# A change to a kernel

A Trainium2 kernel in Tile. Each change is traced through the code before it is run; then its result is given, and at the end why.

## The inputs

From the reference program:

~~~python
D_MODEL = 1024
BATCH = 1
SEQ = 1024
DEPTH = 1
HEAD_DIM = 64
D_ATTN = D_MODEL // 2
D_RWKV = D_MODEL - D_ATTN
D_MIX = D_ATTN + D_RWKV
N_ATTN_HEADS = D_ATTN // HEAD_DIM
N_RWKV_HEADS = D_RWKV // HEAD_DIM
DILATED_BRANCHES = ((128, 1), (512, 4), (2048, 16))
Q_BLOCK = 128
LORA_DECAY = 32
LORA_AAA = 32
LORA_MV = 32
LORA_GATE = 96
D_FF = 4 * D_MODEL
NORM_EPS = 1e-6
GN_EPS = 64e-5
N_SHIFT = 3 * D_RWKV + LORA_DECAY + LORA_AAA + LORA_GATE
N_COLS_FIRST = 3 * D_ATTN + N_SHIFT
N_COLS_REST = N_COLS_FIRST + LORA_MV
kernel_name = "hybrid_dilated_attn_rwkv7_sandwich"
_drawn_inputs = setup_inputs
def setup_inputs(seed: int = 0) -> dict:
    key = jax.random.key(seed)
    ks = iter(jax.random.split(key, 40))
    f32 = jnp.float32
    nrm = lambda shape, scale: jax.random.normal(next(ks), shape, f32) * scale
    gain = lambda shape: 1.0 + nrm(shape, 0.05)
    L1 = DEPTH - 1
    return {
        "x": nrm((BATCH, SEQ, D_MODEL), 1.0),
        "norm_mix_pre": gain((DEPTH, D_MODEL)),
        "norm_mix_post": gain((DEPTH, D_MODEL)),
        "norm_ffn_pre": gain((DEPTH, D_MODEL)),
        "norm_ffn_post": gain((DEPTH, D_MODEL)),
        "w_in_first": nrm((D_MODEL, N_COLS_FIRST), D_MODEL ** -0.5),
        "w_in_rest": nrm((L1, D_MODEL, N_COLS_REST), D_MODEL ** -0.5),
        "mu_shift": jax.random.uniform(next(ks), (DEPTH, N_SHIFT), f32),
        "mu_shift_mv": jax.random.uniform(next(ks), (L1, LORA_MV), f32),
        "attn_out_gain": gain((DEPTH, D_ATTN)),
        "decay_w0": jax.random.uniform(next(ks), (DEPTH, D_RWKV), f32, -5.0, 0.0),
        "decay_up": nrm((DEPTH, LORA_DECAY, D_RWKV), 0.5 * LORA_DECAY ** -0.5),
        "aaa_a0": nrm((DEPTH, D_RWKV), 0.1),
        "aaa_up": nrm((DEPTH, LORA_AAA, D_RWKV), 0.5 * LORA_AAA ** -0.5),
        "mv_v0": nrm((L1, D_RWKV), 0.5),
        "mv_up": nrm((L1, LORA_MV, D_RWKV), 0.5 * LORA_MV ** -0.5),
        "gate_up": nrm((DEPTH, LORA_GATE, D_RWKV), LORA_GATE ** -0.5),
        "k_k": 0.85 + nrm((DEPTH, D_RWKV), 0.1),
        "k_a": 1.0 + nrm((DEPTH, D_RWKV), 0.1),
        "r_k": nrm((DEPTH, N_RWKV_HEADS, HEAD_DIM), 0.1),
        "gn_w": gain((DEPTH, D_RWKV)),
        "gn_b": nrm((DEPTH, D_RWKV), 0.02),
        "w_out": nrm((DEPTH, D_MIX, D_MODEL), D_MIX ** -0.5),
        "w_ffn_up": nrm((DEPTH, D_MODEL, D_FF), D_MODEL ** -0.5),
        "w_ffn_down": nrm((DEPTH, D_FF, D_MODEL), D_FF ** -0.5),
    }
def setup_inputs(seed=0):
    import zlib
    import numpy as np
    out = dict(_drawn_inputs(seed))
    spreads = {}
    factors = {'decay_up': 5.252, 'aaa_a0': 3.836, 'gn_w': 3.302, 'gn_b': 8.0}
    for name, (base, spread) in spreads.items():
        noise = np.random.default_rng([zlib.crc32(name.encode()), seed]).standard_normal(out[name].shape)
        drawn = base * np.exp(spread * noise) if base else spread * noise
        out[name] = __import__('jax').numpy.asarray(drawn.astype(out[name].dtype))
    for name, factor in factors.items():
        out[name] = (out[name] * factor).astype(out[name].dtype)
    return out
~~~

## The kernel

This version passes the check below. Parts that the changes do not touch are left out, as marked.

~~~python
import math
import numpy as np
import concourse.bass as bass
import concourse.tile as tile
from concourse import mybir
F32 = mybir.dt.float32
F32R = mybir.dt.float32r
I32 = mybir.dt.int32
AF = mybir.ActivationFunctionType
OP = mybir.AluOpType
AX = mybir.AxisListType
PSUM = bass.MemoryType.PSUM
DRAM = bass.MemoryType.DRAM
P = 128
S = 1024
D = 1024
# ... lines 17 to 27 left out
PRI = (300, 600, 3500, 2500)
PC_GPRE, PC_GFFN, PC_GATT, PC_MU, PC_MUL = 0, 8, 16, 20, 32
PC_W0, PC_A0, PC_KK, PC_KA, PC_RK, PC_N = 34, 38, 42, 46, 50, 54
CC_ID, CC_BONE, CC_MASK, CC_MK32, CC_MN, CC_N = 0, 128, 130, 258, 322, 386
def hybrid_kernel(tc, x, par, cst, strip, win, wup_lora, gup, gnwb, grow, wout, wup, wdown, out, dbg=None):
    nc = tc.nc
    PE, V, A, G = nc.tensor, nc.vector, nc.scalar, nc.gpsimd
    dbg = dbg or {}
    def mm(o, lhsT, rhs, start=True, stop=True):
        return PE.matmul(o, lhsT, rhs, start=start, stop=stop, skip_group_check=True)
# ... lines 38 to 41 left out
    with (
        tc.tile_pool(name="const", bufs=1) as cp,
        tc.tile_pool(name="stage", bufs=2) as stg,
        tc.tile_pool(name="small", bufs=2) as sm,
        tc.tile_pool(name="psum", bufs=2, space=PSUM) as ps,
        tc.tile_pool(name="dram", bufs=1, space=DRAM) as dp,
    ):
        c = cp.tile([P, CC_N], F32, name="cst")
        pr = cp.tile([P, PC_N], F32, name="par")
        ident = c[:, CC_ID:CC_ID + 128]
        bone = c[:, CC_BONE:CC_BONE + 2]
        mask = c[:, CC_MASK:CC_MASK + 128].rearrange("p (a t) -> p a t", a=2)
        def rsqrt(y, xin, n, nm, tg=""):
            p = xin.shape[0]
            ti = sm.tile([P, 64], I32, name=f"rsi_{nm}", tag="rsi" + tg)[:p, :n]
            m = sm.tile([P, 64], F32, name=f"rsm_{nm}", tag="rsm" + tg)[:p, :n]
            V.tensor_scalar(ti, xin.bitcast(I32), 1, None, op0=OP.logical_shift_right)
            V.tensor_scalar(y.bitcast(I32), ti, -1, MAGIC, op0=OP.mult, op1=OP.add)
            for _ in range(3):
                V.tensor_tensor(m, y, y, OP.mult)
                V.scalar_tensor_tensor(m, m, -0.5, xin, OP.mult, OP.mult)
                V.scalar_tensor_tensor(y, m, 1.5, y, OP.add, OP.mult)
# ... lines 64 to 79 left out
        t_d = dp.tile([2, 512, S], F32, name="t_d")
        zs_d = dp.tile([24, P, S], F32, name="zs_d")
        ar_d = dp.tile([8, P, 2, 4, P], F32, name="ar_d")
        bk_d = dp.tile([8, P, 2, 4, P], F32, name="bk_d")
        v_d = dp.tile([S, 512], F32, name="v_d")
        vc_d = dp.tile([S, 512], F32, name="vc_d")
        n_d = [dp.tile([32, 4160], F32, name=f"n_d{i}") for i in range(2)]
        z_d = [dp.tile([32, 4160], F32, name=f"z_d{i}") for i in range(2)]
        zp_d = dp.tile([8, 64, 2, 4, 2, 64], F32, name="zp_d")
        left = tc.tile_pool(name="hT", bufs=1)
        hpool = left.__enter__()
        hT = hpool.tile([P, 2, KB, S], F32R, name="hT", tag="big")
        ev_ctx = tc.tile_pool(name="ev", bufs=2)
        evp = ev_ctx.__enter__()
        def gcopy(dst, src):
            G.tensor_scalar(dst, src, 1.0, 0.0, op0=OP.mult, op1=OP.add)
        def load_w(src, nm):
            raw = stg.tile([P, KB, P], F32, name=f"wr_{nm}", tag="wr")
            nc.sync.dma_start(raw, src)
            hi = stg.tile([P, KB, P], F32R, name=f"wh_{nm}", tag="wh")
            lo = stg.tile([P, KB, P], F32R, name=f"wl_{nm}", tag="wl")
            A.activation(hi, raw, AF.Copy)
# ... lines 102 to 109 left out
        def proj(nm, blk, evac):
            raw, hi, lo = load_w(wslab(blk), nm)
            G.tensor_tensor(lo, raw, hi.bitcast(F32), OP.subtract)
# ... lines 113 to 116 left out
        mu1 = cp.tile([P, 14], F32, name="mu1")
        zl = l0.tile([P, S], F32, name="zl")
        z2 = l0.tile([32, S + 1], F32, name="z2")
        with tc.tile_pool(name="xin", bufs=1, side="right") as xp:
# ... lines 121 to 129 left out
            def norm_x(t):
                xt, tt = xs[t], slice(t * P, (t + 1) * P)
                sq = xp.tile([P, D], mybir.dt.bfloat16, name=f"xsq{t}", tag="sq")
                A.activation(sq, xt, AF.Square, accum_out=ss[:, t:t + 1])
# ... lines 134 to 141 left out
                for q in range(2):
# ... lines 143 to 148 left out
                    A.activation(hT[:, 0, qs, tt], pt, AF.Copy)
                    V.tensor_tensor(hT[:, 1, qs, tt], pt, hT[:, 0, qs, tt].bitcast(F32), OP.subtract)
            def shift_evac(dst, pz, hf, mu, mu_1, carry):
                o = hf * 512
                A.activation(dst[:, o:o + 512], pz, AF.Copy, scale=mu_1)
                if hf == 0:
                    V.tensor_scalar(carry, pz[:, 511:512], mu, None, op0=OP.mult)
                else:
                    V.tensor_tensor(dst[:, o:o + 1], dst[:, o:o + 1], carry, OP.add)
                V.scalar_tensor_tensor(dst[:, o + 1:o + 512], pz[:, 0:511], mu, dst[:, o + 1:o + 512], OP.mult, OP.add)
# ... lines 159 to 161 left out
            for hf in range(2):
                pg = ps.tile([P, 512], F32, name=f"gp{hf}", tag="z")
                mm(pg, one, gpre[0:1, hf * 512:hf * 512 + 512])
# ... lines 165 to 167 left out
            G.tensor_tensor(lo1, raw1, hi1.bitcast(F32), OP.subtract)
            load_x(2)
            load_x(3)
            nc.sync.dma_start(pr, par)
# ... lines 172 to 174 left out
            V.tensor_tensor(hi2[:, :, 32:64], raw2[:, :, 32:64], hi2[:, :, 0:32].bitcast(F32), OP.subtract)
# ... lines 176 to 178 left out
            V.tensor_scalar(mu1, pr[:, PC_MU:PC_MU + 14], -1.0, 1.0, op0=OP.mult, op1=OP.add)
            cl = sm.tile([P, 1], F32, name="carl", tag="carry")
            V.memset(z2[:, 0:1], 0.0)
            def low1(hf):
                shift_evac(zl, proj_mm("L1", hf, hi1, lo1), hf, pr[:, PC_MUL:PC_MUL + 1], mu1[:, 12:13], cl)
            def low2(hf):
                pz = ps.tile([P, 512], F32, name=f"z_L2_{hf}", tag="z")
                ts = slice(hf * 512, hf * 512 + 512)
                for k in range(KB):
                    for q in range(2):
                        mm(pz, hi2[:, k, :], hT[:, q, k, ts], k == 0 and q == 0, k == KB - 1 and q == 1)
                zt = xp.tile([32, 512], F32, name=f"zt{hf}", tag="zt")
                A.activation(zt, pz[32:64, :], AF.Copy)
                V.tensor_tensor(z2[:, 1 + hf * 512:513 + hf * 512], pz[0:32, :], zt, OP.add)
# ... lines 193 to 199 left out
            shift_evac(zl, pz, 0, pr[:, PC_MUL:PC_MUL + 1], mu1[:, 12:13], cl)
# ... lines 201 to 205 left out
            scanm = l0.tile([P, S], F32, name="scanm")
            G.memset(scanm, 1.0)
            G.memset(scanm[:, 0:S:64], 0.0)
# ... lines 209 to 222 left out
            V.tensor_tensor(LU[64:128], lur[64:128], luh[64:128].bitcast(F32), OP.subtract)
            V.tensor_tensor(gl, gr, gh.bitcast(F32), OP.subtract)
            zero = l0.tile([P, 520], F32, name="zero")
            G.memset(zero, 0.0)
            for i in range(2):
                for q in range(2):
                    nc.sync.dma_start(z_d[i][16 * q:16 * q + 16].rearrange("p (a b) -> (p a) b", b=520), zero)
            low1(1)
            TW = l0.tile([P, S], F32R, name="TW")
            TA = l0.tile([P, S], F32R, name="TA")
            th = l0.tile([32, S], F32, name="th")
            xa0 = l0.tile([32, S], F32, name="xa0")
            A.activation(th, zl[0:32], AF.Tanh)
            V.tensor_copy(xa0, zl[32:64])
            for dst, src in ((TW, th), (TA, xa0)):
                for r in (0, 64):
                    A.activation(dst[r:r + 32], src, AF.Copy)
                for r in (32, 96):
                    V.tensor_tensor(dst[r:r + 32], src, dst[0:32].bitcast(F32), OP.subtract)
            low2(1)
        w0h = cp.tile([P, 8], F32, name="w0h")
        V.tensor_scalar(w0h, pr[:, PC_W0:PC_W0 + 8], 0.5, None, op0=OP.mult)
        ka2 = cp.tile([P, 8], F32, name="ka2")
        V.tensor_scalar(ka2[:, 0:4], pr[:, PC_KA:PC_KA + 4], 0.5, None, op0=OP.mult)
        V.tensor_scalar(ka2[:, 4:8], pr[:, PC_KA:PC_KA + 4], -0.5, 1.0, op0=OP.mult, op1=OP.add)
        maskn = c[:, CC_MN:CC_MN + 64]
        mk32 = cp.tile([P, 64], I32, name="mk32")
        V.tensor_copy(mk32, c[:, CC_MK32:CC_MK32 + 64])
# ... lines 251 to 256 stand in the diff
                    for hf in range(2):
                        pw = ps.tile([P, 512], F32, name=f"pw_{b}_{q}_{hf}", tag="w")
                        mm(pw, LU[:, q, b * P:(b + 1) * P], T_[:, hf * 512:hf * 512 + 512])
                        A.activation(tl2[:, hf * 512:hf * 512 + 512], pw, AF.Tanh, scale=0.5, bias=w0h[:, 4 * q + b:4 * q + b + 1])
                    if q == 0:
                        G.tensor_scalar(tl2, tl2, 1.0, 1.0, op0=OP.mult, op1=OP.add)
                        cm = lp.tile([P, S], F32, name=f"cm{b}", tag="cm")
# ... lines 264 to 283 stand in the diff
                mm3(pg, sgh[:, tt], sgl[:, tt], gh, gl, True, True)
# ... lines 285 to 291 stand in the diff
        def d_blk(d):
            v = d[0:32]
            return bass.AP(tensor=v.tensor, offset=v.offset, ap=[[1040, P], [64, 16], [1, 16]])
        R = {}
        own = (slice(0, 64), slice(64, 128))
        lo, hi = own
        fl = lambda ap: ap.rearrange("p a t -> p (a t)")
        c8 = lambda ap: ap.rearrange("p (c t) -> p c t", t=64)
        bc = lambda ap, n: ap.unsqueeze(2).to_broadcast([ap.shape[0], ap.shape[1], n])
        def t5(name, tag, bufs=1):
# ... lines 302 to 327 stand in the diff
                V.tensor_copy(c8(nb), bc(n2[:, 8 * f:8 * f + 8], 64))
                for t in range(4):
                    PE.transpose(pn[f][:, t * P:(t + 1) * P], nb[:, t * P:(t + 1) * P], ident)
            AB = []
            for f in range(2):
                k_, cum, tha, r_ = T[f]
                Pt = R["p"].tile([P, 8, 65], F32, name=f"P{p}_{f}", tag="P")
                G.memset(Pt[:, :, 0:1], 1.0)
                A.activation(Pt[:, :, 1:65], c8(cum), AF.Exp, scale=-DECAY)
                A.activation(cum, cum, AF.Exp, scale=DECAY)
                for h in range(2):
# ... lines 339 to 362 stand in the diff
                    for h in range(2):
                        mm(pN[own[h], cc], bk[own[h], cc, 0, :], ar[own[h], cc, 0, :])
                V.tensor_tensor(N[:, 8 * f:8 * f + 8], pN, maskn.unsqueeze(1).to_broadcast([P, 8, 64]), OP.mult)
# ... lines 366 to 380 stand in the diff
            G.memset(Zt, 0.0)
            Zf, Gf = fl(Zt), fl(Gt)
            G.memset(Zf[:, 0:256:17], 1.0)
            V.tensor_copy(Zf[:, 1:255:17], Gf[:, 1:255:17])
            tmp = R["p"].tile([P, 256], F32, name=f"tmp{p}", tag="tmp")
            for i in range(13, -1, -1):
                nj, nk = 14 - i, 15 - i
                t = tmp[:, :nj * nk].rearrange("p (j k) -> p j k", j=nj)
                V.tensor_tensor(t, Gt[:, i, i + 1:].unsqueeze(1).to_broadcast([P, nj, nk]),
# ... lines 390 to 401 stand in the diff
                for cc in range(8):
                    for h in (0, 64):
                        mm(pu[h:h + 64, cc], N[h:h + 64, 8 * f + cc], X[h:h + 64, 8 * f + cc])
                A.activation(W[:, fs], pu, AF.Copy)
            yield 2.4, 1.5
            for f in range(2):
                fs = slice(8 * f, 8 * f + 8)
                pu = bank(f"qu2_{p}_{f}", "bc"[f])
                for cc in range(8):
                    for h in (0, 64):
                        mm(pu[h:h + 64, cc], W[h:h + 64, 8 * f + cc], Z[h:h + 64, 8 * f + cc])
                V.copy_predicated(Z[:, fs], mk32.unsqueeze(1).to_broadcast([P, 8, 64]), pu)
            V.transpose(fl(X), fl(Z))
            yield 2.4, 4.0
            pu = bank(f"qu3_{p}", "b", (P, 16, 32))
            for cc in range(16):
                for h in (0, 64):
                    mm(pu[h + 32:h + 64, cc], N[h:h + 32, cc, 32:64], X[h:h + 32, cc, 0:32])
            for h in (0, 64):
                A.activation(W[h + 32:h + 64, :, 0:32], pu[h + 32:h + 64], AF.Copy)
            yield 1.4, 1.8
            pu = bank(f"qu4_{p}", "c", (P, 16, 32))
            for cc in range(16):
                for h in (0, 64):
                    mm(pu[h:h + 32, cc], W[h + 32:h + 64, cc, 0:32], Z[h + 32:h + 64, cc, 32:64])
            for h in (0, 64):
                A.activation(Z[h:h + 32, :, 32:64], pu[h:h + 32], AF.Copy)
            for h in range(2):
                for c_ in range(2):
                    nc.sync.dma_start(zp_d[:, :, c_, p, h, :].rearrange("n r m -> r n m"), Z[own[h], c_::2])
            yield 1.4, 5.0
        def unit_ab(n, st):
            sm2 = lambda t: t.rearrange("p s m -> p (s m)")
            ar = R["p"].tile([P, 2, 4, 2, 64], F32, name=f"AR{n}", tag="AR")
            k3 = R["p"].tile([P, 2, 4, 2, 64], F32, name=f"K3{n}", tag="K3")
            fm = lambda t: t.rearrange("p c q s m -> p (c q s m)")
            nc.sync.dma_start(fm(ar), ar_d[n].rearrange("n c q m -> n (c q m)"))
            nc.sync.dma_start(fm(k3), bk_d[n].rearrange("n c q m -> n (c q m)"))
            T1 = R["p"].tile([P, 2, 4, 2, 2, 64], F32, name=f"T1_{n}", tag="T1", bufs=2)
            T2 = R["TR"][n % 2]
            Zp = R["p"].tile([64, 16, 64], F32, name=f"Zp{n}", tag="Zq", bufs=2)
            nc.sync.dma_start(fl(Zp), zp_d[n].rearrange("r c q h m -> r (c q h m)"))
            for c_ in range(2):
                pp = [bank(f"p{h}_{n}_{c_}", "w", (P, 4, 2, 64), 2) for h in range(2)]
                for q in range(4):
                    for h in range(2):
                        mm(pp[h][:, q], sm2(k3[own[h], c_, q]), sm2(ar[own[h], c_, q]))
                for h in range(2):
                    V.tensor_tensor(T1[:, c_, :, h], pp[h], mask.unsqueeze(1).to_broadcast([P, 4, 2, 64]), OP.mult)
                if c_ == 0:
                    pt = [bank(f"ptk{h}_{n}", "ab"[h]) for h in range(2)]
                    for cq in range(8):
                        for h in range(2):
                            PE.transpose(pt[h][:, cq], sm2(k3[own[h], cq // 4, cq % 4]), ident[own[h], own[h]])
                    for h in range(2):
                        A.activation(T2[:, :, :, h, 0, :].rearrange("p c q m -> p (c q) m"), pt[h], AF.Copy)
                    yield 1.7, 2.5
            flat = lambda t: t.rearrange("p c q h s m -> p (c q h) s m")
            A.activation(flat(T2[lo])[:, :, 1, :], flat(T1[lo])[:, :, 1, :], AF.Copy)
            for h in range(2):
                nc.sync.dma_start(T1[lo, :, :, h].rearrange("p c q s m -> p (c q) (s m)"),
                                  ar_d[n, own[h]].rearrange("n c q m -> n (c q) m"))
            st[n] = (T1, T2, Zp)
            yield 0.9, 6.0
        def unit_c(n, st, HVs):
            T1, T2, Zp = st.pop(n)
            if n == 0:
                HVs[0] = new_HV(0)
                G.memset(HVs[0][lo, 0], 0.0)
            if n < 7:
                HVs[n + 1] = new_HV(n + 1)
            HV = HVs.pop(n)
            VU = R["p"].tile([P, 2, 8, 64], F32, name=f"VU{n}", tag="VU")
            Y = t5(f"Y{n}", "Y", 2)
            for c_ in range(2):
                tt = slice(n * P + 64 * c_, n * P + 64 * c_ + 64)
                nc.sync.dma_start(fl(VU[hi, c_]), vc_d[tt, :])
            for c_ in range(2):
                O = bank(f"O{n}_{c_}", "c")
                for i in range(8):
                    for s_ in range(2):
                        mm(O[own[s_], i], T1[:, c_, i // 2, i % 2, s_, :], HV[:, c_, i], i == 0, False)
                Rt = R["p"].tile([64, 8, 64], F32, name=f"Rt{n}_{c_}", tag="Rt", bufs=2)
                A.activation(Rt, O[lo], AF.Copy)
                HX = R["p"].tile([64, 8, 64], F32, name=f"HX{n}_{c_}", tag="HX")
                G.tensor_tensor(HX, HV[lo, c_], Rt, OP.subtract)
                yield 1.2, 1.3
                U = bank(f"U{n}_{c_}", "y", (P, 4, 2, 64))
                for i in range(8):
                    mm(U[own[i % 2], i // 2, 0], Zp[:, 8 * c_ + i], Rt[:, i])
                for h in range(2):
                    A.activation(VU[lo, c_, h::2], U[own[h], :, 0], AF.Copy, scale=-0.5)
                yield 0.6, 1.6
                for i in range(8):
                    for s_ in range(2):
                        mm(O[own[s_], i], T2[:, c_, i // 2, i % 2, s_, :], VU[:, c_, i], False, True)
                A.activation(c8(Y)[own[c_]], O[hi], AF.Copy)
                if n < 7 or c_ == 0:
                    dst = HV[lo, 1] if c_ == 0 else HVs[n + 1][lo, 0]
                    V.tensor_tensor(HX, O[lo], HX, OP.add)
                    V.tensor_tensor(dst, HX, bc(R["PcL"][:, 2 * n + c_].rearrange("p q h -> p (q h)"), 64), OP.mult)
                if c_ == 0:
                    yield 1.2, 3.0
            ts = slice(n * P, (n + 1) * P)
            ysq = t5(f"ysq{n}", "ysq")
            A.activation(ysq, Y, AF.Square)
            vr = sm.tile([P, 8], F32, name=f"vr{n}", tag="vr")
            rs = sm.tile([P, 8], F32, name=f"rs{n}", tag="rs")
            V.tensor_reduce(vr, c8(ysq), axis=AX.X, op=OP.add)
            V.tensor_scalar(vr, vr, 1.0 / DH, GN_EPS, op0=OP.mult, op1=OP.add)
            rsqrt(rs, vr, 8, f"gn{n}", "g")
            bv, gg = t5(f"bv{n}", "bv"), t5(f"gg{n}", "gg")
            nc.sync.dma_start(bv, v_d[ts, :])
            nc.sync.dma_start(gg, g_d[ts, :])
            V.tensor_tensor(c8(bv), c8(bv), bc(R["BON"][:, n].rearrange("p q h -> p (q h)"), 64), OP.mult)
            G.tensor_tensor(bv, bv, R["gwb"][:, 1], OP.add)
            V.tensor_tensor(c8(Y), c8(Y), bc(rs, 64), OP.mult)
            G.tensor_tensor(Y, Y, R["gwb"][:, 0], OP.mult)
            V.tensor_tensor(Y, Y, bv, OP.add)
            G.tensor_tensor(Y, Y, gg, OP.mult)
            nc.sync.dma_start(r_d[ts, :], Y)
            yield 1.2, 3.0
        def new_HV(n):
            HV = R["p"].tile([P, 2, 8, 64], F32, name=f"HV{n}", tag="HV", bufs=2)
            for c_ in range(2):
                tt = slice(n * P + 64 * c_, n * P + 64 * c_ + 64)
                nc.sync.dma_start(fl(HV[hi, c_]), vc_d[tt, :])
            return HV
        def v_out(p, hf, zt_):
            pv = bank(f"pv{p}_{hf}", "y")
            for t in range(4):
                PE.transpose(fl(pv[:, 2 * t:2 * t + 2]), zt_[:, t * P:(t + 1) * P], ident)
            mv = sm.tile([P, 8], F32, name=f"mv{p}_{hf}", tag="mv")
            V.tensor_reduce(mv, pv, axis=AX.X, op=OP.add)
# ... lines 536 to 538 left out
            A.activation(c8(vt), pv, AF.Copy)
            V.tensor_tensor(c8(vc), pv, bc(mv, 64), OP.subtract)
            for d, src in ((v_d, vt), (vc_d, vc)):
                nc.sync.dma_start(d[hf * 512:hf * 512 + 512, p * P:(p + 1) * P].rearrange("(t q) m -> q t m", q=P),
                                  src.rearrange("p (t m) -> p t m", t=4))
        def proj_spill(nm, i, shift):
            last = [None]
            def ev(hf, pz):
                zt_ = evp.tile([P, 512], F32, name=f"ev_{nm}_{hf}", tag="ev", bufs=3)
                if shift:
# ... lines 549 to 554 left out
                    A.activation(zb[:, 1:513], pz, AF.Copy, scale=pr[:, PC_MU + i:PC_MU + i + 1])
                    A.activation(zt_, pz, AF.Copy, scale=mu1[:, i:i + 1])
                    G.tensor_tensor(zt_, zt_, zb[:, 0:512], OP.add)
                else:
                    A.activation(zt_, pz, AF.Copy)
                if 8 <= i < 12:
                    v_out(i - 8, hf, zt_)
                else:
                    nc.sync.dma_start(zs_d[i, :, hf * 512:hf * 512 + 512], zt_)
            return ev
        def slabs(todo, done):
            nxt = None
            while todo:
                nm, i, shift = todo.pop(0)
                raw, hi_, lo_ = nxt or load_w(wslab(2 + i), nm)
                if not nxt:
                    G.tensor_tensor(lo_, raw, hi_.bitcast(F32), OP.subtract)
                nxt = None
                if todo:
                    nxt = load_w(wslab(2 + todo[0][1]), todo[0][0])
                    G.tensor_tensor(nxt[2], nxt[0], nxt[1].bitcast(F32), OP.subtract)
                ev = proj_spill(nm, i, shift)
                for hf in range(2):
                    pz = ps.tile([P, 512], F32, name=f"z_{nm}_{hf}", tag="z")
                    ts = slice(hf * 512, hf * 512 + 512)
                    for k in range(KB):
                        mm3(pz, hi_[:, k, :], lo_[:, k, :], hT[:, 0, k, ts], hT[:, 1, k, ts], k == 0, k == KB - 1)
                        if k % 3 == 1:
                            yield 2.0 if k > 1 else 1.4
                    ev(hf, pz)
                done.add(nm)
                yield 0.7
        def drive(todo, jobs):
            now, done, live = 0.0, {}, []
            zdone = set()
            z = slabs(todo, zdone)
            jobs = list(jobs)
            while jobs or live:
                for nm in zdone:
                    done.setdefault(nm, now)
                for j in list(jobs):
                    if all(x in done for x in j[2]):
                        jobs.remove(j)
                        live.append([max([done[x] for x in j[2]] + [0.0]) + j[3], j, None])
                live.sort(key=lambda e: order[e[1][0]])
                for e in live:
                    if e[0] <= now:
                        if e[2] is None:
                            e[2] = e[1][1]()
                        with tc.high_priority(offset=e[1][4]):
                            got = next(e[2], None)
                        if got is None:
                            done[e[1][0]] = now
                            live.remove(e)
# ... lines 609 to 614 stand in the diff
                    now = now + step if step is not None else min(e[0] for e in live)
            return z
        def open_units():
            lp_ctx.__exit__(None, None, None)
            l0_ctx.__exit__(None, None, None)
            R["ctx"] = tc.tile_pool(name="rwkv", bufs=1, side="right")
            R["p"] = R["ctx"].__enter__()
            R["PcL"] = R["p"].tile([64, 16, 4, 2], F32, name="PcL")
            R["BON"] = R["p"].tile([P, 8, 4, 2], F32, name="BON")
            R["gwb"] = R["p"].tile([P, 2, 512], F32, name="gwb")
            for q in range(2):
                nc.sync.dma_start(R["gwb"][:, q], gnwb[q:q + 1, :].to_broadcast([P, 512]))
            R["TR"] = [R["p"].tile([P, 2, 4, 2, 2, 64], F32, name=f"TR{i}") for i in range(2)]
            for i in range(2):
                G.memset(R["TR"][i][hi].rearrange("p c q h s m -> p (c q h) s m")[:, :, 1, :], 0.0)
            yield 0.0, 0.0
# ... lines 631 to 645 stand in the diff
        R["ctx"].__exit__(None, None, None)
        ev_ctx.__exit__(None, None, None)
        ev_ctx = tc.tile_pool(name="ev2", bufs=2)
        evp = ev_ctx.__enter__()
        w2_ctx = tc.tile_pool(name="w2", bufs=4, side="right")
        w2p = w2_ctx.__enter__()
        at_ctx = tc.tile_pool(name="attn", bufs=2, side="right")
        ap_ = at_ctx.__enter__()
        stripT = ap_.tile([P, S], F32, name="stripT", bufs=1)
        nc.sync.dma_start(stripT, strip)
        def attn_pair(p):
            QS, KH, KL = [], [], []
            for h in range(2):
                qr = ap_.tile([P, S], F32, name=f"qr{p}_{h}", tag="raw")
                for d in range(2):
                    nc.sync.dma_start(qr[own[d]], zs_d[12 + p, h * 64:h * 64 + 64, :])
                qs = ap_.tile([P, S], F32R, name=f"qs{p}_{h}", tag="qs")
                G.tensor_scalar(qs, qr, -0.125, 0.0, op0=OP.mult, op1=OP.add)
                V.scalar_tensor_tensor(qs[64:128], qr[64:128], -0.125, qs[64:128].bitcast(F32), OP.mult, OP.subtract)
                QS.append(qs)
            for h in range(2):
                kr = ap_.tile([P, S], F32, name=f"kr{p}_{h}", tag="raw")
                for d in range(2):
                    nc.sync.dma_start(kr[own[d]], zs_d[16 + p, h * 64:h * 64 + 64, :])
                kh = ap_.tile([P, S], F32R, name=f"kh{p}_{h}", tag="kh")
                kl = ap_.tile([P, S], F32R, name=f"kl{p}_{h}", tag="kl")
                gcopy(kh, kr)
                V.tensor_tensor(kl, kr, kh.bitcast(F32), OP.subtract)
                KH.append(kh)
                KL.append(kl)
            vT = ap_.tile([P, S], F32, name=f"vT{p}", tag="raw")
            nc.sync.dma_start(vT, zs_d[20 + p])
            Vt = ap_.tile([P, 8, P], F32, name=f"Vt{p}", tag="Vt", bufs=1)
            for q in range(2):
# ... lines 680 to 682 left out
                A.activation(Vt[:, 4 * q:4 * q + 4, :], pt, AF.Copy)
            den = sm.tile([P, 8, 2], F32, name=f"den{p}", tag="den")
            rden = sm.tile([P, 8, 2], F32, name=f"rden{p}", tag="rden")
            pend = []
            def av(po, i, ii, PTs):
                for j in range(i + 1):
                    for h in range(2):
                        mm(po[own[h], ii], Vt[:, j, h * 64:h * 64 + 64], PTs[h][:, j], j == 0, j == i)
            for qg in range(2):
                po = ps.tile([P, 4, P], F32, name=f"po{p}_{qg}", tag="b", bufs=1)
                for ii in range(4):
# ... lines 694 to 696 left out
                    for h in range(2):
                        Sx = ap_.tile([P, S], F32, name=f"S{p}_{i}_{h}", tag="Sx", bufs=3)
                        mn = sm.tile([P, 2], F32, name=f"mn{p}_{i}_{h}", tag="mn", bufs=4)
                        nbk = 1 if w <= 512 else 2
                        for k in range(nbk):
                            lo, hi = 512 * k, min(w, 512 * k + 512)
                            pS = ps.tile([P, 512], F32, name=f"pS{p}_{i}_{h}_{k}", tag="w")
                            for q in range(2):
                                mm(pS[:, :hi - lo], QS[h][:, i * P:(i + 1) * P], (KH, KL)[q][h][:, lo:hi], q == 0, q == 1)
                            so = S - w + lo
                            V.tensor_tensor_reduce(Sx[:, lo:hi], pS[:, :hi - lo], stripT[:, so:so + hi - lo], 1.0,
                                                   3e38 if k == 0 else mn[:, 0:1], OP.add, OP.min,
                                                   accum_out=mn[:, k:k + 1])
                        A.activation(Sx[:, :w], Sx[:, :w], AF.Exp, scale=-1.0, bias=mn[:, nbk - 1:nbk],
                                     accum_out=den[:, i, h:h + 1])
                        PT = ap_.tile([P, 8, P], F32, name=f"PT{p}_{i}_{h}", tag="PT", bufs=4)
                        for k in range(nbk):
# ... lines 714 to 717 left out
                            if k == 0:
                                A.activation(PT[:, 0:nb_], pt[:, 0:nb_], AF.Copy)
                            else:
                                V.tensor_copy(PT[:, 4:4 + nb_], pt[:, 0:nb_])
                        PTs.append(PT)
                    pend.append((i, ii, PTs))
                    if ii > 0:
                        av(po, *pend.pop(0))
                av(po, *pend.pop(0))
                oT = ap_.tile([P, 4, P], F32, name=f"oT{p}_{qg}", tag="oT", bufs=1)
                A.activation(oT, po, AF.Copy)
# ... lines 729 to 738 left out
        def load_wo(k, pool, tag):
            raw = stg.tile([P, D], F32, name=f"wo{k}", tag="wr")
            nc.sync.dma_start(raw, wout[k * P:(k + 1) * P, :])
            w = WO[k] = pool.tile([P, 2, D], F32R, name=f"WO{k}", tag=tag, bufs=4)
            if k < 4:
                ga = pr[:, PC_GATT + k:PC_GATT + k + 1]
                A.activation(w[:, 0], raw, AF.Copy, scale=ga)
                V.scalar_tensor_tensor(w[:, 1], raw, ga, w[:, 0].bitcast(F32), OP.mult, OP.subtract)
            else:
                A.activation(w[:, 0], raw, AF.Copy)
                G.tensor_tensor(w[:, 1], raw, w[:, 0].bitcast(F32), OP.subtract)
        for p in range(3):
            with tc.high_priority(offset=PRI[3]):
# ... lines 752 to 760 left out
        if "R" in dbg:
            nc.sync.dma_start(dbg["R"], r_d)
# ... lines 763 to 772 left out
        def half_t(t, m, g, tag):
# ... lines 774 to 776 left out
            mx = stg.tile([P, 2, 4, P], F32R, name=f"mx{g}{t}", tag="wh" if g == "r" else "wl")
            A.activation(mx[:, 0], pt, AF.Copy)
            V.tensor_tensor(mx[:, 1], pt, mx[:, 0].bitcast(F32), OP.subtract)
# ... lines 780 to 784 left out
        def half_a(t, tag):
# ... lines 786 to 789 left out
            A.activation(ja, m, AF.Square, accum_out=s_)
            V.tensor_scalar(s_, s_, 1.0 / 512, NORM_EPS, op0=OP.mult, op1=OP.add)
            rsqrt(sa[:, 1, t:t + 1], s_, 1, f"a{t}", "wa")
# ... lines 793 to 800 left out
        def mix_x1(t, pm, y=None):
# ... lines 802 to 804 left out
            st = sm.tile([P, 8], F32, name=f"st{t}", tag="st", bufs=4)
            jm = mp.tile([P, 512], BF, name=f"jm{t}", tag="jm", bufs=1)
            if y is None:
                y = mp.tile([P, D], F32, name=f"y{t}", tag="y")
                src = pm
            else:
                src = [y[:, n * 512:n * 512 + 512] for n in range(2)]
                for n in range(2):
                    V.tensor_tensor(src[n], src[n], pm[n], OP.add)
# ... lines 814 to 896 left out
        with tc.tile_pool(name="ffn", bufs=1) as fp:
# ... lines 898 to 900 left out
            for fb in range(NFB):
# ... lines 902 to 917 left out
                    wr = stg.tile([P, D], F32, name=f"wd{cb}", tag="wr")
# ... lines 919 to 923 left out
                for t in range(8):
                    tt = slice(t * P, (t + 1) * P)
                    for n in range(2):
# ... lines 927 to 934 left out
                        if fb == NFB - 1:
                            if n == 0:
                                xt = stg.tile([P, D], F32, name=f"xf{t}", tag="wr")
                                nc.sync.dma_start(xt, x_d[tt, :])
                                st = sm.tile([P, 8], F32, name=f"sf{t}", tag="st", bufs=4)
# ... lines 940 to 998 left out
def kernel(**inputs):
# ... lines 1000 to 1004 left out
    for name in _INS:
        a = np.ascontiguousarray(t[name])
        arrays[f"in_{name}_dram"] = a
        args.append(nc.dram_tensor(f"in_{name}_dram", a.shape, mybir.dt.from_np(a.dtype), kind="ExternalInput").ap())
    args.append(nc.dram_tensor("out_0_dram", (S, D), F32, kind="ExternalOutput").ap())
# ... lines 1010 to 1013 left out
~~~

## The check

Each version is built for the chip and then run in the instruction-level simulator with its race detector on. The run must end, and the outputs must be finite and agree with the reference within bounds. A version can fail by a data race, a semaphore race, a deadlock, NaN or inf, wrong values, a read of memory that it has not written, or a refusal by the build. The simulator fills memory that was never written with NaN and refuses most reads of bytes that still belong to an earlier tile. Tile gives a tile its slot at its first write; tiles of one tag take their slots in the order in which the code first writes them, while other ready work may be reordered; a deadlock over slots is found when the kernel is built.

## Change 1, to the kernel above

~~~diff
--- before.py
+++ after.py
@@ -251,6 +251,18 @@
         lp_ctx = tc.tile_pool(name="lora", bufs=1, side="right")
         lp = lp_ctx.__enter__()
         def lora():
+            sg = lp.tile([P, S], F32, name="sg")
+            V.memset(sg[32:64], 0.0)
+            V.tensor_scalar(sg[0:32], z2[:, 1:], mu1[0:32, 13:14], None, op0=OP.mult)
+            V.scalar_tensor_tensor(sg[0:32], z2[:, 0:S], pr[0:32, PC_MUL + 1:PC_MUL + 2], sg[0:32], OP.mult, OP.add)
+            A.activation(sg[0:32], sg[0:32], AF.Tanh, scale=0.5)
+            A.activation(sg[64:128], zl[64:128], AF.Tanh, scale=0.5)
+            V.tensor_scalar(sg[0:32], sg[0:32], 0.5, 0.5, op0=OP.mult, op1=OP.add)
+            V.tensor_scalar(sg[64:128], sg[64:128], 0.5, 0.5, op0=OP.mult, op1=OP.add)
+            sgh = lp.tile([P, S], F32R, name="sgh")
+            sgl = lp.tile([P, S], F32R, name="sgl")
+            A.activation(sgh, sg, AF.Copy)
+            V.tensor_tensor(sgl, sg, sgh.bitcast(F32), OP.subtract)
             for b in range(4):
                 for q, T_ in ((0, TW), (1, TA)):
                     tl2 = lp.tile([P, S], F32, name=f"tl{b}_{q}", tag="tl2", bufs=2)
@@ -264,20 +276,7 @@
                         V.tensor_tensor_scan(cm, scanm, tl2, 0.0, OP.mult, OP.add)
                         tl2 = cm
                     nc.sync.dma_start(t_d[q, b * P:(b + 1) * P, :], tl2)
-                    yield 0.5, 2.2
-            sg = lp.tile([P, S], F32, name="sg")
-            V.memset(sg[32:64], 0.0)
-            V.tensor_scalar(sg[0:32], z2[:, 1:], mu1[0:32, 13:14], None, op0=OP.mult)
-            V.scalar_tensor_tensor(sg[0:32], z2[:, 0:S], pr[0:32, PC_MUL + 1:PC_MUL + 2], sg[0:32], OP.mult, OP.add)
-            A.activation(sg[0:32], sg[0:32], AF.Tanh, scale=0.5)
-            A.activation(sg[64:128], zl[64:128], AF.Tanh, scale=0.5)
-            V.tensor_scalar(sg[0:32], sg[0:32], 0.5, 0.5, op0=OP.mult, op1=OP.add)
-            V.tensor_scalar(sg[64:128], sg[64:128], 0.5, 0.5, op0=OP.mult, op1=OP.add)
-            sgh = lp.tile([P, S], F32R, name="sgh")
-            sgl = lp.tile([P, S], F32R, name="sgl")
-            A.activation(sgh, sg, AF.Copy)
-            V.tensor_tensor(sgl, sg, sgh.bitcast(F32), OP.subtract)
-            yield 0.0, 6.0
+                    yield 0.5, 1.5
             for t in range(8):
                 pg = ps.tile([P, 512], F32, name=f"g{t}", tag="w")
                 tt = slice(t * P, (t + 1) * P)
@@ -285,7 +284,7 @@
                 go = lp.tile([P, 512], F32, name=f"go{t}", tag="go", bufs=2)
                 A.activation(go, pg, AF.Copy)
                 nc.scalar.dma_start(g_d[t * P:(t + 1) * P, :], go)
-                yield 0.7, 1.0
+                yield 0.7, 0.7
         def d_full(d, h):
             v = d[h * 16:h * 16 + 16]
             return bass.AP(tensor=v.tensor, offset=v.offset, ap=[[64, 64], [4160, 16], [1, 64]])
@@ -302,26 +301,32 @@
             return R["p"].tile([P, 512], F32, name=name, tag=tag, bufs=bufs)
         def bank(name, tag, shape=(P, 8, 64), bufs=1):
             return ps.tile(list(shape), F32, name=name, tag=tag, bufs=bufs)
+        def norms(p):
+            pst = bank(f"pst{p}", "a", (P, 512))
+            Ks[p] = []
+            for f in range(2):
+                k_ = t5(f"kz{p}_{f}", "Y", 2)
+                nc.sync.dma_start(k_, zs_d[4 + p, :, 512 * f:512 * f + 512])
+                Ks[p].append(k_)
+                sq = t5(f"sq{p}_{f}", "Rt", 2)
+                A.activation(sq, k_, AF.Square, scale=pr[:, PC_KK + p:PC_KK + p + 1])
+                for t in range(4):
+                    mm(pst[:, 8 * f + 2 * t:8 * f + 2 * t + 2], sq[:, t * P:(t + 1) * P], bone)
+            n1 = sm.tile([P, 16], F32, name=f"n1_{p}", tag="n1")
+            n2 = N2[p] = sm.tile([P, 16], F32, name=f"n2_{p}", tag="n2")
+            V.tensor_scalar(n1, pst[:, 0:16], 1e-24, None, op0=OP.max)
+            rsqrt(n2, n1, 16, f"kk{p}", "k")
+            yield 2.0, 4.0
         def pre_pair(p):
             col = lambda base: pr[:, base + p:base + p + 1]
             bs, hv = slice(p * P, (p + 1) * P), (slice(0, 512), slice(512, 1024))
-            PcL, BON = R["PcL"], R["BON"]
+            PcL, BON, n2 = R["PcL"], R["BON"], N2.pop(p)
             T = []
-            pst = bank(f"pst{p}", "a", (P, 512))
             for f in range(2):
                 t = R["p"].tile([P, 4, 512], F32, name=f"in{p}_{f}", tag="T1", bufs=2)
-                T.append([t[:, i] for i in range(4)])
-                for d, src in zip(T[f], (zs_d[4 + p, :, hv[f]], t_d[0, bs, hv[f]], t_d[1, bs, hv[f]], zs_d[p, :, hv[f]])):
+                T.append([Ks[p][f]] + [t[:, i] for i in range(3)])
+                for d, src in zip(T[f][1:], (t_d[0, bs, hv[f]], t_d[1, bs, hv[f]], zs_d[p, :, hv[f]])):
                     nc.sync.dma_start(d, src)
-                sq = t5(f"sq{p}_{f}", ("bv", "ysq")[f])
-                A.activation(sq, T[f][0], AF.Square, scale=col(PC_KK))
-                for t in range(4):
-                    mm(pst[:, 8 * f + 2 * t:8 * f + 2 * t + 2], sq[:, t * P:(t + 1) * P], bone)
-            n1 = sm.tile([P, 16], F32, name=f"n1_{p}", tag="n1")
-            n2 = sm.tile([P, 16], F32, name=f"n2_{p}", tag="n2")
-            V.tensor_scalar(n1, pst[:, 0:16], 1e-24, None, op0=OP.max)
-            rsqrt(n2, n1, 16, f"kk{p}", "k")
-            yield 2.0, 6.0
             pn = [bank(f"pn{p}_{f}", "bc"[f], (P, 512)) for f in range(2)]
             for f in range(2):
                 nb = t5(f"nb{p}_{f}", ("bv", "ysq")[f])
@@ -339,24 +344,15 @@
                     gcopy(PcL[:, 8 * f:8 * f + 8, p, h], Pt[own[h], :, 64])
                 kk = t5(f"kk{p}_{f}", "gg")
                 V.scalar_tensor_tensor(kk, k_, col(PC_KK), pn[f], OP.mult, OP.mult)
-                km = t5(f"km{p}_{f}", ("bv", "ysq")[f])
-                A.activation(km, tha, AF.Identity, scale=ka2[:, p:p + 1], bias=ka2[:, 4 + p:5 + p])
-                V.tensor_tensor(km, km, k_, OP.mult)
                 ar = R["p"].tile([P, 8, 2, 64], F32, name=f"ar{p}_{f}", tag="HV", bufs=2)
                 bk = R["p"].tile([P, 8, 2, 64], F32, name=f"bk{p}_{f}", tag=("AR", "K3")[f])
                 AB.append((ar, bk))
                 V.tensor_tensor(ar[:, :, 0, :], c8(kk), Pt[:, :, 0:64], OP.mult)
-                V.scalar_tensor_tensor(tha, tha, 1.0, kk, OP.add, OP.mult)
-                V.tensor_tensor(bk[:, :, 0, :], c8(tha), c8(cum), OP.mult)
                 G.tensor_tensor(ar[:, :, 1, :], c8(r_), Pt[:, :, 1:65], OP.mult)
-                V.scalar_tensor_tensor(r_, r_, col(PC_RK), km, OP.mult, OP.mult)
-                V.tensor_tensor(bk[:, :, 1, :], c8(km), c8(cum), OP.mult)
-                for d, src in ((ar_d, ar), (bk_d, bk)):
-                    for c_ in range(2):
-                        nc.sync.dma_start(d[4 * f:4 * f + 4, :, c_, p, :].rearrange("t n m -> n t m"),
-                                          src[:, c_::2].rearrange("p t s m -> p t (s m)"))
-            yield 0.9, 10.0
-            N = R["p"].tile([P, 16, 64], F32, name=f"N{p}", tag="N")
+                V.scalar_tensor_tensor(kk, tha, 1.0, kk, OP.add, OP.mult)
+                V.tensor_tensor(bk[:, :, 0, :], c8(kk), c8(cum), OP.mult)
+            yield 0.9, 8.0
+            N = R["p"].tile([P, 16, 64], F32, name=f"N{p}", tag="N", bufs=2)
             for f, (ar, bk) in enumerate(AB):
                 pN = bank(f"pN{p}_{f}", "w", bufs=2)
                 for cc in range(8):
@@ -366,15 +362,28 @@
             for h in range(2):
                 nc.sync.dma_start(d_full(n_d[p % 2], h), N[own[h]])
             Ns[p] = N
-            yield 2.6, 1.0
+            for f in range(2):
+                k_, cum, tha, r_ = T[f]
+                ar, bk = AB[f]
+                km = t5(f"km{p}_{f}", ("bv", "ysq")[f])
+                A.activation(km, tha, AF.Identity, scale=ka2[:, p:p + 1], bias=ka2[:, 4 + p:5 + p])
+                V.tensor_tensor(km, km, k_, OP.mult)
+                V.tensor_tensor(bk[:, :, 1, :], c8(km), c8(cum), OP.mult)
+                V.scalar_tensor_tensor(r_, r_, col(PC_RK), km, OP.mult, OP.mult)
+                for d, src in ((ar_d, ar), (bk_d, bk)):
+                    for c_ in range(2):
+                        nc.sync.dma_start(d[4 * f:4 * f + 4, :, c_, p, :].rearrange("t n m -> n t m"),
+                                          src[:, c_::2].rearrange("p t s m -> p t (s m)"))
+            Ks.pop(p)
+            yield 2.6, 6.0, f"N{p}"
             pb = bank(f"pb{p}", "a", (P, 512))
             for f in range(2):
                 for t in range(4):
                     mm(pb[:, 8 * f + 2 * t:8 * f + 2 * t + 2], T[f][3][:, t * P:(t + 1) * P], bone)
             V.tensor_copy(BON[:, :, p, :], pb[:, 0:16].rearrange("p (t h) -> p t h", h=2))
-            yield 1.8, 3.0
-        def inverse(p):
-            N, nd, zd = Ns.pop(p), n_d[p % 2], z_d[p % 2]
+            yield 1.8, 0.0
+        def subst(p):
+            nd, zd = n_d[p % 2], z_d[p % 2]
             Gt = R["p"].tile([P, 16, 16], F32, name=f"G{p}", tag="G")
             nc.sync.dma_start(Gt, d_blk(nd))
             Zt = R["p"].tile([P, 16, 16], F32, name=f"Zt{p}", tag="Zt")
@@ -390,12 +399,15 @@
                                 Zt[:, i + 1:, i + 2:].rearrange("p k j -> p j k"), OP.mult)
                 V.tensor_reduce(Zt[:, i, i + 2:], t, axis=AX.X, op=OP.add)
             nc.sync.dma_start(d_blk(zd), Zt)
+            yield 0.0, 18.0
+        def merge(p):
+            N, zd = Ns.pop(p), z_d[p % 2]
             t16 = lambda nm, tag, bufs=1: R["p"].tile([P, 16, 64], F32, name=f"{nm}{p}", tag=tag, bufs=bufs)
             Z, X, W = t16("Z", "Z"), t16("X", "VU"), t16("W", "Zq", 2)
             for h in range(2):
                 nc.sync.dma_start(Z[own[h]], d_full(zd, h))
             V.transpose(fl(X), fl(Z))
-            yield 0.0, 26.0
+            yield 0.0, 4.0
             for f in range(2):
                 fs = slice(8 * f, 8 * f + 8)
                 pu = bank(f"qu1_{p}_{f}", "bc"[f])
@@ -609,6 +621,8 @@
                         else:
                             now += got[0]
                             e[0] = now + got[1]
+                            if len(got) > 2:
+                                done[got[2]] = now
                         break
                 else:
                     step = next(z, None)
@@ -631,15 +645,17 @@
         todo = [(f"{n}{p}", 4 * j + p, True) for p in range(4) for j, n in ((1, "k"), (0, "r"))]
         todo += [(f"v{p}", 8 + p, True) for p in range(4)]
         todo += [(f"{n}{p}", 12 + 4 * j + p, False) for p in range(4) for j, n in ((0, "aq"), (1, "ak"), (2, "av"))]
-        st, HVs, Ns = {}, {}, {}
+        st, HVs, Ns, Ks, N2 = {}, {}, {}, {}, {}
         jobs = [("lora", lora, [], 8.0, 0), ("open", open_units, ["lora"], 0.0, 0)]
         for p in range(4):
-            jobs.append((f"pre{p}", lambda p=p: pre_pair(p), ["open", f"k{p}", f"r{p}"] + ([f"pre{p - 1}"] if p else []), 6.0 if p == 0 else 3.0, PRI[0]))
+            jobs.append((f"norm{p}", lambda p=p: norms(p), ["open", f"k{p}"] + ([f"N{p - 1}"] if p else []), 5.0, PRI[0]))
+            jobs.append((f"pre{p}", lambda p=p: pre_pair(p), [f"norm{p}", f"r{p}"] + ([f"pre{p - 1}"] if p else []), 0.0, PRI[0]))
         for p in range(4):
-            jobs.append((f"inv{p}", lambda p=p: inverse(p), [f"pre{p}"] + ([f"inv{p - 1}"] if p else []), 0.0, PRI[1]))
+            jobs.append((f"sub{p}", lambda p=p: subst(p), [f"N{p}"] + ([f"sub{p - 1}"] if p else []) + ([f"mrg{p - 2}"] if p > 1 else []), 0.0, PRI[1]))
+            jobs.append((f"mrg{p}", lambda p=p: merge(p), [f"sub{p}"] + ([f"mrg{p - 1}"] if p else []), 0.0, PRI[1]))
         for n in range(8):
-            jobs.append((f"ab{n}", lambda n=n: unit_ab(n, st), ["inv3"] if n == 0 else [f"c{n - 2}"] if n > 1 else ["ab0"], 3.0 if n == 0 else 0.0, PRI[1]))
-            jobs.append((f"c{n}", lambda n=n: unit_c(n, st, HVs), [f"ab{n}"] + [f"v{p}" for p in range(4)] + ([f"c{n - 1}"] if n else []), 4.0 if n == 0 else 0.0, PRI[2]))
+            jobs.append((f"ab{n}", lambda n=n: unit_ab(n, st), ["pre3"] if n == 0 else [f"c{n - 2}"] if n > 1 else ["ab0"], 3.0 if n == 0 else 0.0, PRI[1]))
+            jobs.append((f"c{n}", lambda n=n: unit_c(n, st, HVs), [f"ab{n}", "mrg3"] + [f"v{p}" for p in range(4)] + ([f"c{n - 1}"] if n else []), 4.0 if n == 0 else 0.0, PRI[2]))
         order = {j[0]: i for i, j in enumerate(jobs)}
         with tc.manual_schedule(engines={mybir.EngineType.PE}):
             rest = drive(todo, jobs)
~~~

### Trace

1. Hunks in order.
   - `lora`: the sg/sgh/sgl block moves ahead of the b/q loop; yields shorten.
   - New `norms(p)`: PSUM tag "a", tags "Y" and "Rt", n1, n2.
   - `pre_pair`: takes K from `Ks`; `kk` is overwritten in place; km, bk half 1 and the ar_d/bk_d stores move after N. N gets two slots. A third yield value marks `N{p}`.
   - `inverse` splits into `subst` (G, Zt, tmp, z_d) and `merge` (Z, X on "VU", W on "Zq", zp_d).
   - `drive` records `got[2]`.
   - Jobs: `norm`, `sub` and `mrg` are added; `ab0` needs only `pre3`; `c{n}` needs `mrg3`.

2. lora. Does sg read bytes nobody wrote? z2 columns 0 to 1024 come from `V.memset(z2[:, 0:1], 0.0)` and `low2(0/1)`; zl from `low1`. sg rows 0:32, 32:64 and 64:128 are all filled before `A.activation(sgh, sg, AF.Copy)`. mu1 is written earlier. Sound.

3. norms. `zs_d[4 + p]` is stored by slab k{p} (i = 4 + p), and `norm{p}` needs `k{p}`. "Y" has 2 slots, so kz of p+1 needs kz of p released. The last K read is `V.tensor_tensor(km, km, k_, OP.mult)`, emitted before `yield 2.6, 6.0, f"N{p}"`, and norm p+1 needs N{p}. These operands sit in SBUF or are one PSUM input on Vector, which are legal. pst of p+1 and pb of p share "a"; each is consumed within its own emission chunk, so neither order ties a knot.

4. pre_pair. Does the new kk destroy a needed value? `ar[:, :, 0]` reads the old kk before `V.scalar_tensor_tensor(kk, tha, 1.0, kk, OP.add, OP.mult)`. tha stays intact for the later km. pN reads only half 0 of bk and ar. The stores follow both halves of bk. The arithmetic is unchanged.

5. subst and merge through DRAM. n_d[0] is rewritten by N2 after sub0's read; z_d[p%2] is guarded by `mrg{p - 2}`. N0 and N1 fill both N slots; N2 needs merge 0's reads. From N0, about 18 for sub plus roughly 14 to the last N read gives 32, against about 46 or more until N2. That leaves room.

6. Space. N adds 4096 bytes. The rwkv tags printed sum to: PcL 512, BON 256, gwb 4096, TR 16384, T1 16384, AR and K3 8192, Zq 8192, VU 4096, Y 4096, Rt 4096, HX 2048, HV 8192, bv/ysq/gg 6144, P 2080, N 8192, G/Zt/tmp 3072, Z 4096 = 100128. hT is 65536 and the wr/wh/wl slots of stage 24576, giving 190240. Tiles of ev (zb, vt, vc) stand in left-out lines, so the total cannot be formed. The Trainium skill's SBUF page puts about 208 KiB at a kernel's disposal per partition; the margin may be slim, but no refusal follows from printed lines.

7. unit_ab's first chunk holds `nc.sync.dma_start(fl(Zp), zp_d[n]...)`, which reads all p of zp_d. Only merge writes zp_d, slice p at a time, in its last chunk. Formerly `inv3` closed this. Is merge 3 emitted first now? Take N3 marked at time 0.
   - pre3 resumes at 6.0, adds 1.8, ends at 7.8. ab0 may start at 10.8.
   - sub3 resumes no sooner than 18.0, and mrg3 then waits 4.0 before its first W.
   So ab0's read of zp_d[0] comes before merge 3's write in program order, and Tile gives a read no dependence on a later write. Slice p = 3 would be unwritten memory at that read.

8. Slots of "Zq" (2). Writers: merge's W (`A.activation(W[:, fs], pu, AF.Copy)`) and unit_ab's Zp. Zp0 is released only after unit_c 0's `mm(U[...], Zp[:, 8 * c_ + i], Rt[:, i])` for both c_. `c0` needs `mrg3`, so it is emitted after merge 3. Can Zp0 and Zp1 both precede W3?
   - ab0: 10.8, +1.7 +2.5 = 15.0, +0.9 +6.0 = 21.9, done. ab1 needs only `["ab0"]`, delay 0: Zp1 at about 21.9, without rounding.
   - `now` moves by slab steps of up to 2.0, so each wait overruns by about 0.8. ab1 then lands near 25.
   - merge p costs 4.0 + 3.9 + 6.4 + 3.2 + 6.4 = 23.9, near 28 with five overruns. The N period is 5 + 6 + 8.9 + 2.6 = 22.5, near 25. Since `mrg{p}` needs `mrg{p - 1}`, merges fall behind: mrg0 runs N0+19 to +47, mrg1 to +75, mrg2 to +103, which is N3+28. W3 then comes near N3+33. Even without lag it is about N3+23.
   Zp1 therefore most likely precedes W3.

9. Consequence. First-write order on "Zq" is W2, Zp0, Zp1, W3. W2 is last read by merge 2's qu4 matmuls and frees. Zp0 and Zp1 then hold both slots. W3 waits for Zp0's release, so for c0's U matmuls. `tc.manual_schedule(engines={...PE})` keeps PE in code order, and merge 3's qu2 matmuls, which read W3, stand before c0's. qu2 waits for W3, W3 for Zp0's release, that release for a matmul behind qu2. This is a cycle, and it is found when the kernel is built.

10. Other tags. T1 frees after pre3's pb, before ab0; the stored HV, AR and K3 tiles are finished too. X of merge 3 and VU0 share "VU" in code order. `len(got) > 2` only adds a done mark. Nothing further turns up.

11. Weighing. Step 7's early read is present whichever way the timing falls, but it needs a built kernel. Step 8's cycle depends on the emission clock, which favours ab1 before W3 by several units, and it stops the build first. The forecast is a deadlock over the "Zq" slots; if ab1 fell after W3, the unwritten zp_d read would be met instead.

Verdict before the run: it deadlocks (chance of passing: 4 in 100).

### Result

The version deadlocked.

~~~text
DeadlockException: Deadlock detected!
Tile gg1_3595 (needed by I-3597, InstDMACopy from kernel.py::527) is waiting for a slot of tag 'gg' of pool 'rwkv' (bufs=1); all of that tag's slots are held by gg0_3340.
Tile wh_aq0_2946 (needed by I-2948, InstActivation from kernel.py::101) is waiting for a slot of tag 'wh' of pool 'stage' (bufs=2); all of that tag's slots are held by wh_v2_2456, wh_v3_2777.
Tile W3_2771 (needed by I-2823, InstActivation from kernel.py::417) is waiting for a slot of tag 'Zq' of pool 'rwkv' (bufs=2); all of that tag's slots are held by Zp0_2472, Zp1_2691.
Tile AR3_3652 (needed by I-3654, InstDMACopy from kernel.py::450) is waiting for a slot of tag 'AR' of pool 'rwkv' (bufs=1); all of that tag's slots are held by AR2_3397.
Tile K33_3653 (needed by I-3655, InstDMACopy from kernel.py::451) is waiting for a slot of tag 'K3' of pool 'rwkv' (bufs=1); all of that tag's slots are held by K32_3398.
Tile wr_av0_3238 (needed by I-3239, InstDMACopy from kernel.py::98) is waiting for a slot of tag 'wr' of pool 'stage' (bufs=2); all of that tag's slots are held by wr_ak0_3114, wr_aq0_2944.
If the tiles on a line above must be live at the same time, raise bufs= for their tag or give some of them another tag.
  line 1026, in kernel: with tile.TileContext(nc) as tc:
~~~

## Trying a fix

Steps 7 to 9 found it: `Zp0` and `Zp1` hold both `Zq` slots, `W3` waits, and `Zp0`'s readers stand behind merge 3 on TensorE; that `Zp` load also precedes merge 3's `zp_d` store. Allocation and load belong in `unit_c`, behind `mrg3`; adding `mrg3` to `ab0` would undo its early start.

~~~diff
--- before.py
+++ after.py
@@ -452,6 +452,4 @@
             T1 = R["p"].tile([P, 2, 4, 2, 2, 64], F32, name=f"T1_{n}", tag="T1", bufs=2)
             T2 = R["TR"][n % 2]
-            Zp = R["p"].tile([64, 16, 64], F32, name=f"Zp{n}", tag="Zq", bufs=2)
-            nc.sync.dma_start(fl(Zp), zp_d[n].rearrange("r c q h m -> r (c q h m)"))
             for c_ in range(2):
                 pp = [bank(f"p{h}_{n}_{c_}", "w", (P, 4, 2, 64), 2) for h in range(2)]
@@ -474,8 +472,10 @@
                 nc.sync.dma_start(T1[lo, :, :, h].rearrange("p c q s m -> p (c q) (s m)"),
                                   ar_d[n, own[h]].rearrange("n c q m -> n (c q) m"))
-            st[n] = (T1, T2, Zp)
+            st[n] = (T1, T2)
             yield 0.9, 6.0
         def unit_c(n, st, HVs):
-            T1, T2, Zp = st.pop(n)
+            T1, T2 = st.pop(n)
+            Zp = R["p"].tile([64, 16, 64], F32, name=f"Zp{n}", tag="Zq", bufs=2)
+            nc.sync.dma_start(fl(Zp), zp_d[n].rearrange("r c q h m -> r (c q h m)"))
             if n == 0:
                 HVs[0] = new_HV(0)
~~~

Every `c{n}` needs `mrg3`, so `W3` is first written before any `Zp`, and each load follows all four `zp_d` stores. `Zp` keeps its size and two slots, so space is unchanged. `ab0` and `ab1` may still precede merge 3; they fit the two `T1` slots, and `ab2` waits for `c0`. The main risk is a fault hidden by the deadlock: values, or a race around the two `N` slots and the shared PSUM tags. Chance of passing: 86 in 100.

The patched version passed the check.

The pass confirms that the patch cures the fault; it was not run on a chip. "all four `zp_d` stores" miscounts: each merge issues four, 16 in all. `ab0` keeps its early start, but each `Zp` load is no longer issued ahead of its unit. It could be issued one unit ahead inside `unit_c`, as `new_HV(n + 1)` is. The hidden faults that the forecast feared did not show.

## Why change 1 failed

The rules that decide come from the check's text (a slot is given at the first write, and the first writes of one tag keep code order) and from the code, where `manual_schedule` keeps PE in code order. Before the change, `["inv3"]` on `ab0` put every `W` ahead of `Zp0`, and every store into `zp_d` ahead of its first load. The gg, AR, K3, wr and wh lines are likely queues behind the cycle.

On a chip. The build stops while the instructions are being ordered, so no program exists and nothing reaches a chip.

The trace in hindsight. The forecast was right, by the right cause; steps 8 and 9 decided it.

Step 2 is false in "zl from `low1`": the first half comes from `shift_evac(zl, pz, 0, ...)` and only `low1(1)` is printed. Its `low2(0)` rests on left-out lines.

Step 7's early read of `zp_d` was not run; the patched version does not have it. The step names only slice p = 3. By step 8's clock merge 2 ends near N3+28, so its store falls near N3+22, after `ab0`, and slice p = 2 would likely be unwritten too.

The recount confirms 22.5, 23.9, 10.8 and 21.9. The 0.8 overrun was a guess, but the message settles that both `Zp` tiles came first. Step 6's doubt about space is settled by the pass of the patched version, whose tiles keep their sizes and slot counts.

To carry over. When a job's start dependency is loosened, list each tag it shares with the job it may now overtake, and check whether the early tiles can fill all slots while their last reader stands behind the overtaken job, in a fixed engine order or because it needs that job's result. Check also every DRAM buffer that the old dependency made complete.
